# Ordering on the SP queue between the Pool engine's weight sums for the paired input projections and the first output-weight loads into the shared raw-weight buffer

A Trainium2 kernel in raw Bass, reviewed for correctness before it was run.

## The reference

~~~python
import math
import jax
import jax.numpy as jnp
from jax import lax
import numpy as np
D_MODEL = 1024
BATCH = 1
SEQ = 128
DEPTH = 2
DEC_BATCH = 1
DEC_SEQ = 512
PAST_LEN = 128
GRID_W = 64
D_A = D_MODEL
FOURIER_GROUPS = 4
FOURIER_GROUP_DIM = D_A // FOURIER_GROUPS
D_B = D_MODEL
CONV_K = 3
FC_IN = 2 * D_A + 4 * D_B
SSD_EXPAND = 2
SSD_D_INNER = SSD_EXPAND * D_MODEL
SSD_HEAD_DIM = 64
SSD_HEADS = SSD_D_INNER // SSD_HEAD_DIM
SSD_GROUPS = 8
SSD_D_STATE = 128
SSD_CONV_DIM = SSD_D_INNER + 2 * SSD_GROUPS * SSD_D_STATE
SSD_IN = SSD_D_INNER + SSD_CONV_DIM + 2 * SSD_HEADS
CHUNK = 128
EPS = 1e-6
kernel_name = "hybrid_fourier_shortconv_ssd_diffusion_step"
def rmsnorm(x, g):
    xf = x.astype(jnp.float32)
    y = xf * lax.rsqrt(jnp.mean(xf * xf, axis=-1, keepdims=True) + EPS)
    return (y * g.astype(jnp.float32)).astype(x.dtype)
def dwconv3(u, w, rows, row_len):
    bsz, L, C = u.shape
    ug = u.reshape(bsz, rows, row_len, C)
    up = jnp.pad(ug, ((0, 0), (0, 0), (1, 1), (0, 0)))
    y = up[:, :, :-2] * w[0] + up[:, :, 1:-1] * w[1] + up[:, :, 2:] * w[2]
    return y.reshape(bsz, L, C)
def fc_mixer(h, w_in, conv_w, w_out, rows, row_len):
    bsz, L, _ = h.shape
    proj = h @ w_in
    u_a, z_a, b_b, c_b, v_b, z_b = jnp.split(proj, 6, axis=-1)
    ua = u_a.astype(jnp.float32).reshape(bsz, L, FOURIER_GROUPS, FOURIER_GROUP_DIM)
    y_a = jnp.fft.fftn(ua, axes=(1, 3), norm="ortho").real.reshape(bsz, L, D_A).astype(h.dtype)
    y_a = y_a * jax.nn.silu(z_a)
    y_b = b_b * dwconv3(c_b * v_b, conv_w, rows, row_len)
    y_b = y_b * jax.nn.silu(z_b)
    return jnp.concatenate([y_a, y_b], axis=-1) @ w_out
def ssd_scan(x, dt, a, b_in, c_in, h0):
    bsz, L, H, P = x.shape
    G, N = b_in.shape[2], b_in.shape[3]
    R = H // G
    nc = L // CHUNK
    xd = (x * dt[..., None]).reshape(bsz, nc, CHUNK, G, R, P)
    la_cum = jnp.cumsum((dt * a).reshape(bsz, nc, CHUNK, G, R), axis=2)
    bc = b_in.reshape(bsz, nc, CHUNK, G, N)
    cc = c_in.reshape(bsz, nc, CHUNK, G, N)
    causal = jnp.tril(jnp.ones((CHUNK, CHUNK), dtype=bool))[None, None, :, :, None, None]
    seg = la_cum[:, :, :, None] - la_cum[:, :, None, :]
    decay = jnp.exp(jnp.where(causal, seg, -jnp.inf))
    cb = jnp.einsum('bclgn,bcsgn->bclsg', cc, bc)
    y_diag = jnp.einsum('bclsgr,bcsgrp->bclgrp', decay * cb[..., None], xd)
    decay_to_end = jnp.exp(la_cum[:, :, -1:] - la_cum)
    st = jnp.einsum('bclgn,bclgr,bclgrp->bcgrpn', bc, decay_to_end, xd)
    chunk_decay = jnp.exp(la_cum[:, :, -1])
    def step(hc, inp):
        st_c, dec_c = inp
        return hc * dec_c[..., None, None] + st_c, hc
    h_final, h_in = lax.scan(step, h0.reshape(bsz, G, R, P, N),
                             (jnp.swapaxes(st, 0, 1), jnp.swapaxes(chunk_decay, 0, 1)))
    h_in = jnp.swapaxes(h_in, 0, 1)
    y_off = jnp.einsum('bclgn,bcgrpn,bclgr->bclgrp', cc, h_in, jnp.exp(la_cum))
    y = (y_diag + y_off).reshape(bsz, L, H, P)
    return y, h_final.reshape(bsz, H, P, N)
def ssd_mixer(h, w_in, conv_w, conv_b, dt_bias, a_log, d_skip, norm_g, w_out, h0_f, h0_b):
    bsz, L, _ = h.shape
    proj = h @ w_in
    z = proj[..., :SSD_D_INNER]
    xbc = proj[..., SSD_D_INNER:SSD_D_INNER + SSD_CONV_DIM]
    dt_raw = proj[..., SSD_D_INNER + SSD_CONV_DIM:]
    xbc = jax.nn.silu(dwconv3(xbc, conv_w, 1, L) + conv_b).astype(jnp.float32)
    xs = xbc[..., :SSD_D_INNER].reshape(bsz, L, SSD_HEADS, SSD_HEAD_DIM)
    bs = xbc[..., SSD_D_INNER:SSD_D_INNER + SSD_GROUPS * SSD_D_STATE].reshape(bsz, L, SSD_GROUPS, SSD_D_STATE)
    cs = xbc[..., SSD_D_INNER + SSD_GROUPS * SSD_D_STATE:].reshape(bsz, L, SSD_GROUPS, SSD_D_STATE)
    dt = jax.nn.softplus(dt_raw.astype(jnp.float32).reshape(bsz, L, 2, SSD_HEADS)
                         + dt_bias.astype(jnp.float32))
    a = -jnp.exp(a_log.astype(jnp.float32))
    y_f, hf = ssd_scan(xs, dt[:, :, 0], a[0], bs, cs, h0_f.astype(jnp.float32))
    flip = lambda t: jnp.flip(t, axis=1)
    y_b, hb = ssd_scan(flip(xs), flip(dt[:, :, 1]), a[1], flip(bs), flip(cs), h0_b.astype(jnp.float32))
    y = y_f + flip(y_b) + d_skip.astype(jnp.float32)[:, None] * xs
    y = y.reshape(bsz, L, SSD_D_INNER) * jax.nn.silu(z.astype(jnp.float32))
    yg = y.reshape(bsz, L, SSD_GROUPS, SSD_D_INNER // SSD_GROUPS)
    yg = yg * lax.rsqrt(jnp.mean(yg * yg, axis=-1, keepdims=True) + EPS)
    y = yg.reshape(bsz, L, SSD_D_INNER) * norm_g.astype(jnp.float32)
    return y.astype(h.dtype) @ w_out, hf.astype(h.dtype), hb.astype(h.dtype)
def trunk(x, cond, rows, row_len, h0, w_mod, b_mod, norm_g, fc_w_in, fc_conv_w, fc_w_out,
          ssd_w_in, ssd_conv_w, ssd_conv_b, ssd_dt_bias, ssd_a_log, ssd_d, ssd_norm_g,
          ssd_w_out, final_norm_g):
    cond_act = jax.nn.silu(cond)
    states = []
    for layer in range(DEPTH):
        shift, scale, gate = jnp.split(cond_act @ w_mod[layer] + b_mod[layer], 3, axis=-1)
        hm = rmsnorm(x, norm_g[layer]) * (1 + scale[:, None]) + shift[:, None]
        i = layer // 2
        if layer % 2 == 0:
            out = fc_mixer(hm, fc_w_in[i], fc_conv_w[i], fc_w_out[i], rows, row_len)
        else:
            out, hf, hb = ssd_mixer(hm, ssd_w_in[i], ssd_conv_w[i], ssd_conv_b[i], ssd_dt_bias[i],
                                    ssd_a_log[i], ssd_d[i], ssd_norm_g[i], ssd_w_out[i],
                                    h0[:, i, 0], h0[:, i, 1])
            states.append(jnp.stack([hf, hb], axis=1))
        x = x + gate[:, None] * out
    return rmsnorm(x, final_norm_g), jnp.stack(states, axis=1)
def setup_inputs(seed: int = 0) -> dict:
    key = jax.random.key(seed)
    ks = jax.random.split(key, 24)
    nrm = lambda k, shape, s: jax.random.normal(k, shape, jnp.float32) * s
    ne = (DEPTH + 1) // 2
    no = DEPTH // 2
    dt0 = jnp.exp(jax.random.uniform(ks[14], (no, 2, SSD_HEADS), jnp.float32,
                                     minval=math.log(1e-3), maxval=math.log(1e-1)))
    return {
        "x_prompt": nrm(ks[0], (BATCH, SEQ, D_MODEL), 1.0),
        "x_sample": nrm(ks[1], (DEC_BATCH, DEC_SEQ, D_MODEL), 1.0),
        "state_ssm": nrm(ks[2], (DEC_BATCH, no, 2, SSD_HEADS, SSD_HEAD_DIM, SSD_D_STATE), 0.3),
        "c": nrm(ks[3], (DEC_BATCH, D_MODEL), 1.0),
        "c_ctx": nrm(ks[4], (D_MODEL,), 1.0),
        "w_mod": nrm(ks[5], (DEPTH, D_MODEL, 3 * D_MODEL), D_MODEL ** -0.5),
        "b_mod": nrm(ks[6], (DEPTH, 3 * D_MODEL), 0.02),
        "norm_g": 1.0 + nrm(ks[7], (DEPTH, D_MODEL), 0.02),
        "fc_w_in": nrm(ks[8], (ne, D_MODEL, FC_IN), D_MODEL ** -0.5),
        "fc_conv_w": nrm(ks[9], (ne, CONV_K, D_B), CONV_K ** -0.5),
        "fc_w_out": nrm(ks[10], (ne, D_A + D_B, D_MODEL), (D_A + D_B) ** -0.5),
        "ssd_w_in": nrm(ks[11], (no, D_MODEL, SSD_IN), D_MODEL ** -0.5),
        "ssd_conv_w": nrm(ks[12], (no, CONV_K, SSD_CONV_DIM), CONV_K ** -0.5),
        "ssd_conv_b": nrm(ks[13], (no, SSD_CONV_DIM), 0.02),
        "ssd_dt_bias": dt0 + jnp.log(-jnp.expm1(-dt0)),
        "ssd_a_log": jnp.log(jax.random.uniform(ks[15], (no, 2, SSD_HEADS), jnp.float32, minval=1.0, maxval=16.0)),
        "ssd_d": 1.0 + nrm(ks[16], (no, SSD_HEADS), 0.1),
        "ssd_norm_g": 1.0 + nrm(ks[17], (no, SSD_D_INNER), 0.02),
        "ssd_w_out": nrm(ks[18], (no, SSD_D_INNER, D_MODEL), SSD_D_INNER ** -0.5),
        "final_norm_g": 1.0 + nrm(ks[19], (D_MODEL,), 0.02),
    }
def reference(x_prompt, x_sample, state_ssm, c, c_ctx, w_mod, b_mod, norm_g, fc_w_in, fc_conv_w,
              fc_w_out, ssd_w_in, ssd_conv_w, ssd_conv_b, ssd_dt_bias, ssd_a_log, ssd_d,
              ssd_norm_g, ssd_w_out, final_norm_g):
    params = (w_mod, b_mod, norm_g, fc_w_in, fc_conv_w, fc_w_out, ssd_w_in, ssd_conv_w,
              ssd_conv_b, ssd_dt_bias, ssd_a_log, ssd_d, ssd_norm_g, ssd_w_out, final_norm_g)
    h0_ctx = jnp.zeros((x_prompt.shape[0],) + state_ssm.shape[1:], x_prompt.dtype)
    y_prompt, new_state_ssm = trunk(x_prompt, c_ctx[None, :], 1, x_prompt.shape[1], h0_ctx, *params)
    rows = x_sample.shape[1] // GRID_W
    y_sample, _ = trunk(x_sample, c, rows, GRID_W, state_ssm, *params)
    return (y_prompt, y_sample, new_state_ssm)
_drawn_inputs = setup_inputs
def setup_inputs(seed=0):
    import zlib
    import numpy as np
    out = dict(_drawn_inputs(seed))
    spreads = {}
    factors = {'ssd_d': 4.353, 'ssd_norm_g': 6.856, 'final_norm_g': 2.801}
    for name, (base, spread) in spreads.items():
        noise = np.random.default_rng([zlib.crc32(name.encode()), seed]).standard_normal(out[name].shape)
        drawn = base * np.exp(spread * noise) if base else spread * noise
        out[name] = jnp.asarray(drawn.astype(out[name].dtype))
    for name, factor in factors.items():
        out[name] = (out[name] * factor).astype(out[name].dtype)
    return out
~~~

## The kernel before

This version failed with a data race:

~~~text
RaceCondition: Single-core race (core 0)
WRITE(raw_w) without proper synchronization with prior op READ(raw_w) which is Pool instruction #145, but this WRITE is only synchronized with Pool instructions through #144. The current op is SDMA packets on HWDGE queue of SP (qSPDynamicHW) engines 0,1,2,3,4,5,6,7,8,9,10,11,12,13,14,15 (#121 on engine 0).
Prior Instruction I-12749 :  PL TensorTensor wait:S[w_sums]>=86 out=[dt.float32@raw_w_set+2560:[[4096, 128], [1, 512]]] in=[dt.float32@raw_w_set+512:[[4096, 128], [1, 512]], dt.float32@raw_w_set+1024:[[4096, 128], [1, 512]]] op=AluOpType.subtract  update:S[w_sums]++1
Current Instruction I-327 :  SP DMACopy wait:S[lo_ready]>=153 out=[dt.float32@raw_w_set:[[4096, 128], [512, 2], [1, 512]]] in=[dt.float32@in_fc_w_out_dram_set:[[1024, 128], [131072, 2], [1, 512]]] queue=qSPDynamicHW mode=Copy oob_is_err=True cce_op=AluOpType.bypass single_packet=False ant_dge_precooked=True  update:S[landed0]+=16
~~~

Parts that the change does not touch are left out, as marked.

~~~python
from contextlib import ExitStack
import concourse.bass as bass
from concourse import mybir
F32 = mybir.dt.float32
F32R = mybir.dt.float32r
ALU = mybir.AluOpType
ACT = mybir.ActivationFunctionType
P = 128
D = 1024
KT = D // P
LAT, CTX = 512, 128
TOK = LAT + CTX
NT = TOK // P
SEGS = ((0, LAT), (LAT, TOK))
HALF = TOK // 2
FC_IN = 6 * D
UNIT = 1024
RING = 4
EPS = 1e-6
N_PLAIN = 4
PAIRS = range(2, 24)
PARTS = 7
N_OUT = 16
OUT0 = 160
IN1 = OUT0 + N_OUT
G = 8
UPG = 6
OUT1 = IN1 + G * UPG
UNITS = OUT1 + N_OUT
SKIPPED = OUT0 // 4 - 1
HEADS = 32
DI = 2048
SSD_IN = 6208
# ... lines 34 to 41 left out
def build_step(nc, A, outs):
    y_prompt, y_sample, new_state = outs
    mod_scr = nc.dram_tensor("mod_scr", (4, 2, D), F32, kind="Internal").ap()
    x1_scr = nc.dram_tensor("x1_scr", (P, NT * D), F32, kind="Internal").ap()
    l_scr = nc.dram_tensor("l_scr", (64, TOK), F32, kind="Internal").ap()
    y_scr = nc.dram_tensor("y_scr", (P, 16, TOK), F32, kind="Internal").ap()
# ... lines 48 to 52 left out
    with ctx:
        def sb(name, shape, dt=F32):
            return ctx.enter_context(nc.sbuf_tensor(name, shape, dt))
        def sem(name):
            return ctx.enter_context(nc.semaphore(name))
        PS = ctx.enter_context(nc.psum_tensor("PS", [P, 8, 512], F32))
# ... lines 59 to 80 left out
        with nc.sbuf_tensor("under", [P, 20480], F32), nc.sbuf_tensor("s_ops", [P, 5120], F32R) as s_ops:
            pass
        NBIG = 26500
        big = sb("big", [P, NBIG])
        def carve(off, *dims):
# ... lines 86 to 89 left out
            v = big[:, off:off + n]
            if len(dims) == 2:
                return v.rearrange("p (a b) -> p a b", a=dims[0])
            if len(dims) == 3:
                return v.rearrange("p (a b c) -> p a b c", a=dims[0], b=dims[1])
            if len(dims) == 4:
                return v.rearrange("p (a b c d) -> p a b c d", a=dims[0], b=dims[1], c=dims[2])
            return v
# ... lines 98 to 110 left out
        HG = 129
# ... lines 112 to 179 left out
        GTW = 206
        GT = take(G, GTW)
        CPG = take(G, 16)
# ... lines 183 to 229 left out
        half_landed = [sem(f"half_landed{k}") for k in range(2)]
        w_sums = sem("w_sums")
        s_done, s_hi = sem("s_done"), sem("s_hi")
        modw_landed = [sem(f"modw_landed{t}") for t in range(2)]
# ... lines 234 to 334 left out
        RING_STEPS = (list(range(8)) + list(range(16, 24)), list(range(8, 16)) + list(range(24, 32)))
        SPLITS = (list(range(24)), RING_STEPS[1])
        SPLIT_BASE = (0, len(SPLITS[0]))
        TAIL = (range(8, 16), range(0, 8))
# ... lines 339 to 409 left out
        OUT_TILES = {2: 22, 4: 23, 9: 24, 10: 25, 11: 26, 12: 27, 13: 28, 14: 29, 15: 30, 16: 31}
# ... lines 411 to 494 left out
        TPAIR = (2, 4, 2, 4, 6)
# ... lines 496 to 694 left out
        PAIR_COLS = {n: pair_cols(n) for n in PAIRS}
        H0, H1 = slice(0, HALF), slice(HALF, TOK)
        B11, T2, B21, T3, T1, T4, B22 = range(PARTS)
        BANK = (0, 1, 2, 3, 0, 1, 2)
# ... lines 699 to 751 left out
        def part_hi(act, n, r):
# ... lines 753 to 758 left out
            else:
                act.wait_ge(w_sums, 4 * (n - 2) + {T1: 1, T2: 2, T4: 3, T3: 4}[r])
            act.activation(qhi[r], b22_raw[n % 2] if r == B22 else qraw[r], ACT.Copy).then_inc(hi_ready, 3 if (n, r) == (23, B22) else 1)
        def part_lo(dve, n, r):
# ... lines 763 to 765 left out
        def weights_pool(pool, n):
# ... lines 767 to 769 left out
            else:
                pool.wait_ge(lo_ready, pair_base(n - 1) + T1 + 1)
            pool.tensor_tensor(qraw[T1], qraw[T3], qraw[B11], ALU.subtract).then_inc(w_sums, 1)
            quarter_wait(pool, n, 1)
            pool.wait_ge(w_sums, 4 * n - 7)
            pool.tensor_tensor(qraw[T2], b22_raw[n % 2], qraw[T1], ALU.subtract).then_inc(w_sums, 1)
            if n > 2:
                pool.wait_ge(lo_ready, pair_base(n - 1) + T4 + 1)
            pool.wait_ge(w_sums, 4 * n - 6)
            pool.tensor_tensor(qraw[T4], qraw[T2], qraw[B21], ALU.subtract).then_inc(w_sums, 1)
            pool.tensor_tensor(qraw[T3], b22_raw[n % 2], qraw[T3], ALU.subtract).then_inc(w_sums, 1)
        def pair_dst(n):
            return {"u": ut, "za": sz_a, "c": cv_c, "v": cv, "b": cv_c, "zb": sz_b}[kind(n)]
# ... lines 783 to 987 left out
        MOD_TILE = {2: 0, 3: 2, 5: 5, 7: 8, 8: 11, 9: 12, 11: 13, 12: 14, 13: 15, 15: 16, 16: 17, 17: 18, 19: 19, 20: 20, 21: 21}
# ... lines 989 to 1125 left out
        MOD_LOADS = {2: (2,), 3: (3, 4), 4: (5, 6), 5: (7,), 6: (8, 9), 7: (10,), 8: (11, 12), 9: (13,), 10: (14,), 12: (15,), 13: (16,),
                     14: (17,), 16: (18,), 17: (19,), 18: (20,), 20: (21,), 21: (22,), 22: (23,)}
        def pair_pool(pool):
# ... lines 1129 to 1134 left out
            mod_load(pool, 1)
            for n in PAIRS:
                if n < 23:
                    weights_pool(pool, n + 1)
# ... lines 1139 to 1176 left out
        EL, DTO, WDT, DEC, DLT, NLB = 0, 8, 16, 24, 32, 36
# ... lines 1178 to 1359 left out
        TAP_RANGES = {0: ((0, 0, HALF - 1), (0, HALF - 1, HALF), (1, HALF, LAT - 1), (1, LAT, TOK - 1)),
                      2: ((0, 1, HALF), (1, HALF, HALF + 1), (1, HALF + 1, LAT), (1, LAT + 1, TOK))}
        BODY = {
# ... lines 1363 to 1384 left out
        LAST = {
# ... lines 1386 to 1403 left out
        PROLOGUE = """
# ... lines 1405 to 1409 left out
        class Body:
# ... lines 1411 to 1416 left out
            def steps(self, engine):
                for step in PROLOGUE if not self.ssd else BODY[engine] if self.proj else LAST[engine]:
                    name = step.rstrip("0123456789")
                    yield name, [int(d) for d in step[len(name):]]
            def unit(self, k):
                return 12 * self.i + (IN1 + 6 * (self.par + 1) + k), (6 * (self.par + 1) + k) % RING
# ... lines 1423 to 1660 left out
                    dve.scalar_tensor_tensor(out=sz[:, k, :], in0=zth[:, k % 2, :], scalar=1.0, in1=zs,
                                             op0=ALU.add, op1=ALU.mult).then_inc(proj_free, 1)
                elif ev == "lo":
                    split_lo(dve, B.split_unit(k), B.unit(k)[1])
                elif ev == "M":
                    cnt, slot = B.count2(k)
                    dve.wait_ge(lfb_landed[slot], 16 * cnt + 16)
                    if k >= 2:
                        dve.wait_ge(g_done, b0 + k - 1)
                    for h in range(4):
                        e = dve.scalar_tensor_tensor(out=ea[:, r, h, :], in0=lfb[:, slot, h, :], scalar=table(tab, DLT, 4)[:, k, h:h + 1],
                                                     in1=lfb[:, slot, 4 + h, :], op0=ALU.add, op1=ALU.min)
                    e.then_inc(m_done, 1)
                elif ev == "cbd":
                    dve.wait_ge(cbc_done, 2 * g + 2)
                    dve.tensor_tensor(cbj, cb, ident.unsqueeze(1).to_broadcast([P, NT, P]), ALU.mult).then_inc(cbj_done, 1)
                    dve.wait_ge(cbj_done, g + 1)
                    dve.tensor_reduce(cbd, cbj, mybir.AxisListType.X, ALU.add).then_inc(cbd_done, 1)
                    dve.wait_ge(cbd_done, g + 1)
                    dve.tensor_tensor(dx, cbd.unsqueeze(2).to_broadcast([P, NT, 4]), table(tab, DTO + 4, 4), ALU.mult).then_inc(dx_step, 1)
                    dve.wait_ge(dx_step, g + 1)
                    dve.tensor_tensor(dx, dx, tab[:, 200:204].unsqueeze(1).to_broadcast([P, NT, 4]), ALU.add).then_inc(dx_done, 1)
                elif ev == "G":
                    dve.wait_ge(dtm_done, b0 + k + 1)
                    dve.wait_ge(cbc_done, 2 * g + (1 if k < 4 else 2))
                    dve.tensor_tensor(wt[:, r, :, :], wt[:, r, :, :], cb[:, k, :].unsqueeze(1).to_broadcast([P, 4, P]), ALU.mult).then_inc(w_full, 1)
                    dve.wait_ge(w_full, b0 + k + 1)
                    dve.wait_ge(exp_done, b0 + k + 1)
                    if k >= 2:
                        dve.wait_ge(y_ready, b0 + k - 1)
                    dve.tensor_tensor(gm[:, r, :, :], ea[:, r, :, :], wt[:, r, :, :], ALU.mult).then_inc(g_done, 1)
                elif ev == "hup":
                    dve.wait_ge(st_ready, 3 * g + k + 1)
                    dve.wait_ge(hd_done, 3 * g + k + 1)
                    dve.tensor_tensor(hs[:, k + 1, :], PS[:, (4, 5, 4)[k], :], hd, ALU.add).then_inc(st_done, 1)
                elif ev == "yt":
                    dve.wait_ge(y_ready, b0 + k + 1)
                    if k >= 1:
                        dve.wait_ge(u_done, b0 + k)
                    dve.tensor_tensor(yo.rearrange("p (h q) -> p h q", h=8), PS[:, (6, 4)[k % 2], :].rearrange("p (h q) -> p h q", h=8),
                                      heads(EL, 8, k), ALU.mult).then_inc(t_done, 1)
                elif ev == "ya":
                    dve.wait_ge(u_done, b0 + k + 1)
                    dve.wait_ge(y_ready, b0 + k + 1)
                    if k >= 2:
                        dve.wait_ge(yn_done, b0 + k - 1)
                    dve.tensor_tensor(aa[:, r, :], PS[:, (7, 5)[k % 2], 0:256], uu[:, r, :], ALU.add).then_inc(a_step, 1)
                    dve.wait_ge(a_step, b0 + k + 1)
                    dve.tensor_tensor(aa[:, r, :], aa[:, r, :], sz[:, k, :], ALU.mult).then_inc(gz_done, 1)
        def ssd_pool(pool, B):
            g, n = B.g, B.n
            b0 = 5 * g
            tab = gt[:, B.par, :]
            ch = Chain(pool, pool_step, 8 * g)
            def xh(c):
                return xb[:, c, 0:256].rearrange("p (h q) -> p h q", h=4)
            def heads(col):
                return col.unsqueeze(2).to_broadcast([P, 4, 64])
            def hv(v):
                return v.rearrange("p (h q) -> p h q", h=4)
            if not B.ssd:
                return
            pool.wait_ge(grp_done, n)
            for ev, a in B.steps("Pool"):
                k = a[0]
                r = (B.par + k) % 2
                if ev == "xw":
                    pool.wait_ge(tok_done, b0 + (4 if k == 0 else 5))
                    for d in range(2):
                        c = (k, 3 - k)[d] if k < 3 else 4
                        e = pool.tensor_tensor(hv(xws[:, k, 256 * d:256 * d + 256]), xh(c), heads(table(tab, WDT + 4 * d, 4)[:, c, :]), ALU.mult)
                    e.then_inc(xw_done, 1)
                elif ev == "hd":
                    pool.wait_ge(*((hs0_done, g + 1) if k == 0 else (st_done, 3 * g + k)))
                    for d in range(2):
                        c = (k, 3 - k)[d]
                        e = pool.tensor_tensor(hv(hd[:, 256 * d:256 * d + 256]), hv(hs[:, k, 256 * d:256 * d + 256]),
                                               heads(table(tab, DEC + 4 * d, 4)[:, c, :]), ALU.mult)
                    e.then_inc(hd_done, 1)
                elif ev == "u":
                    if k < 4:
                        pool.wait_ge(t_done, 4 * g + k + 1)
                    if k >= 2:
                        pool.wait_ge(gz_done, b0 + k - 1)
                    if k == 0:
                        pool.wait_ge(dx_done, g + 1)
                    xd = pool.tensor_tensor(hv(uu[:, r, :]), xh(k), heads(dx[:, k, :]), ALU.mult)
                    if k == 4:
                        xd.then_inc(u_done, 1)
                    else:
                        ch.tick(xd)
                        ch.tick(pool.tensor_tensor(yo[:, 0:256], yo[:, 0:256], yo[:, 256:512], ALU.add))
                        ch.sync()
                        pool.tensor_tensor(uu[:, r, :], uu[:, r, :], yo[:, 0:256], ALU.add).then_inc(u_done, 1)
                elif ev == "rs":
                    pool.wait_ge(sqy_done, b0 + k + 1)
                    pool.tensor_tensor(ry[:, r:r + 1], ssy[:, r:r + 1], eps_col[:, :], ALU.add).then_inc(msy_done, 1)
                    pool.wait_ge(msy_done, b0 + k + 1)
                    pool.tensor_tensor(ry[:, r:r + 1], ry[:, r:r + 1], half_neg[:, :], ALU.pow).then_inc(ry_done, 1)
                elif ev == "grp":
                    more = (not B.static) or g + 2 < G
                    if not B.static or g + 1 < G:
                        pool.wait_ge(yt_done, b0 + 1)
                        pool.wait_ge(conv_done, 4 * g + 4)
                        groups_copy(pool, g + 1, g + 2 if more else None, 1 - B.par, B.par).then_inc(grp_done, 1)
        def ssd_sp(sp, B):
            g, n = B.g, B.n
            b0 = 5 * g
            for ev, a in B.steps("SP"):
                k = a[0]
                if ev == "ey":
                    early_sp(sp, k)
                    continue
                if ev == "dt":
                    dt_sp(sp, k)
                    continue
                if ev == "ld":
                    u, slot = B.unit(k)
                    sp.wait_ge(lo_ready, u + 3)
                    if B.static and n + 1 >= G:
                        out_load(sp, 1, k)
                    else:
                        ssd_load(sp, 2 * B.i + (B.par + 2), k, (slot + 6) % RING)
                elif ev == "lfb":
                    if B.static and g == G - 1 and k >= 3:
                        continue
                    sp.wait_ge(m_done, b0 + k + 1)
                    gg, c = (g, k + 2) if k < 3 else (g + 1, k - 3)
                    lfb_load(sp, gg, c, B.count2(k)[1])
                elif ev == "nst":
                    sp.wait_ge(sc_done, g + 1)
                    for d in range(2):
                        sp.dma_start(state_view(new_state, d, g)[:, 0], nst.rearrange("p (j n) -> p j n", j=4)[:, 2 * d:2 * d + 2, :]).then_inc(small_stored, 16)
                    if not (B.static and g + 1 == G):
                        sp.wait_ge(h_T, g + 1)
                        for d in range(2):
                            sp.dma_start(h0r[:, 2 * d:2 * d + 2, :], state_view(A["state_ssm"], d, g + 1)[:, 0]).then_inc(h0_landed, 16)
                elif ev == "yst":
                    _, r = B.count2(k)
                    sp.wait_ge(yt_done, b0 + k + 2)
                    sp.dma_start(y_scr[:, bass.ds(2 * g, 2), k * P:(k + 1) * P], ysb[:, r, :, :]).then_inc(y_stored[r], 16)
        def all_groups(eng, part):
            part(eng, Body(-1, 1, ssd=False))
            with eng.Fori(0, 3) as i:
                part(eng, Body(i, 0))
                part(eng, Body(i, 1))
            part(eng, Body(3, 0))
            part(eng, Body(3, 1, proj=False))
        PAR_DMAS = 6
        def quarter_loads(sp, n):
            pair = PAIR_COLS[n]
            for q, (slot, kt0, col) in enumerate(((0, 0, pair[0]), (2, 4, pair[0]), (3, 0, pair[1]), (6, 4, pair[1]))):
                if n == 2:
                    sp.wait_ge(lo_ready, slot // 2 + 1)
                elif q < 3:
                    sp.wait_ge(lo_ready, pair_base(n - 1) + slot + 1)
                elif n == 3:
                    sp.wait_ge(lo_ready, 4)
                else:
                    sp.wait_ge(lo_ready, pair_base(n - 2) + slot + 1)
                if q != 2 and n > (3 if q == 3 else 2):
                    sp.wait_ge(w_sums, 4 * (n - 4) + 4 if q == 3 else 4 * (n - 3) + (1, 3)[q])
                sp.dma_start((b22_raw[n % 2] if q == 3 else qraw[slot]).rearrange("p (k n) -> p k n", n=P),
                             fc_src[:, kt0:kt0 + 4, col:col + P]).then_inc(half_landed[q % 2], 16)
        def out_load(sp, layer, v):
            u = (OUT0, OUT1)[layer] + v
            w = (v + (4 if layer and v >= 8 else 0)) % 8
            sp.dma_start(raw_w[:, u % 4, :].rearrange("p (k n) -> p k n", k=2),
                         wout_src[layer][:, 2 * w:2 * w + 2, 512 * (v // 8):512 * (v // 8) + 512]).then_inc(landed[u % 4], 16)
        @block.sync
        def _(sp):
            xs = A["x_sample"][0].rearrange("(t p) d -> p t d", p=P)
            for t in range(NT):
                sp.dma_start(x[:, t, :], xs[:, t, :] if t < 4 else A["x_prompt"][0]).then_inc(x_landed[t], 16)
            sp.dma_start(praw[0:96, 0, :], A["ssd_conv_w"].rearrange("a k (t n) -> (a k t) n", n=P)).then_inc(par_landed, 16)
            sp.dma_start(praw[96:128, 0, :], A["ssd_conv_b"].rearrange("a (t n) -> (a t) n", n=P)).then_inc(par_landed, 16)
            sp.dma_start(praw[0:16, 1, :], A["norm_g"].rearrange("a (t n) -> (a t) n", n=P)).then_inc(par_landed, 16)
            sp.dma_start(praw[16:40, 1, :], A["fc_conv_w"].rearrange("a k (t n) -> (a k t) n", n=P)).then_inc(par_landed, 16)
            sp.dma_start(praw[40:56, 1, :], A["ssd_norm_g"].rearrange("a (t n) -> (a t) n", n=P)).then_inc(par_landed, 16)
            sp.dma_start(praw[56:72, 1, :], A["b_mod"].rearrange("a (t n) -> (a t) n", n=P)[0:16, :]).then_inc(par_landed, 16)
            def chunk_load(c):
                for t in range(KT):
                    if c == 1 and t % 4 == 0:
                        sp.wait_ge(wm_used, t // 4 + 1)
                    src = wm_src[0][:, t, 0:2 * D].rearrange("p (s n) -> p s n", s=2)[:, :, 512 * c:512 * c + 512]
                    sp.dma_start(wm[:, t], src).then_inc(wm_landed[2 * c + t // 4], 16)
            def first_load(u):
                col = (0, P, D, D + P)[u]
                sp.dma_start(raw_w[:, u, :], fc_src[:, :, col:col + P]).then_inc(landed[u], 16)
            chunk_load(0)
            first_load(0)
            first_load(1)
            first_load(2)
            chunk_load(1)
            first_load(3)
            sp.wait_ge(wm_used, 4)
            sp.dma_start(dft_g, A["dft_group"]).then_inc(dft_landed, 16)
            sp.dma_start(dft_l, A["dft_token"]).then_inc(dft_landed, 16)
            for n in PAIRS:
                quarter_loads(sp, n)
            for v in range(8):
                sp.wait_ge(lo_ready, pair_base(23) + 2 * v + 2 if v < 3 else OUT0 + v - 3)
                out_load(sp, 0, v)
            sp.wait_ge(unit_used, OUT0)
            sp.wait_ge(row_stored, 16)
            for c in range(2):
                sp.dma_start(gate0[:, c, :], mod_scr[0, c].partition_broadcast(P)).then_inc(gate_landed, 16)
            sp.wait_ge(yb_done, 8)
            sp.dma_start(x[:, 0:4, :], xs).then_inc(x_back, 16)
            sp.dma_start(x[:, 4, :], A["x_prompt"][0]).then_inc(x_back, 16)
            for v in range(8, N_OUT):
                sp.wait_ge(lo_ready, OUT0 + v - 3)
                out_load(sp, 0, v)
                if v == 11:
                    sp.wait_ge(row_stored, 48)
                    sp.dma_start(praw3[0:32, :], mod_scr[1:3].rearrange("k c (j n) -> (k c j) n", n=P)).then_inc(p3_landed, 16)
            table_sp(sp)
            params_sp(sp)
            for k in range(4):
                sp.wait_ge(lo_ready, IN1 + k - 3)
                ssd_load(sp, 0, k, k)
            sp.wait_ge(x_updated, 10)
            sp.dma_start(x1_scr[:, 0:4 * D], x[:, 0:4, :].rearrange("p t d -> p (t d)")).then_inc(y_stored[0], 16)
            sp.dma_start(x1_scr[:, 4 * D:5 * D], x[:, 4, :]).then_inc(y_stored[1], 16)
            for k in range(4, 6):
                sp.wait_ge(lo_ready, IN1 + k - 3)
                ssd_load(sp, 0, k, k % RING)
            all_groups(sp, ssd_sp)
            sp.wait_ge(y_ready, 5 * G)
            sp.wait_ge(u_done, 5 * G)
            for r in range(2):
                sp.wait_ge(y_stored[r], 16 + 16 * (18 - r))
            sp.dma_start(yT[:, 12:14, :], y_scr[:, 12:14, :]).then_inc(y_back[6], 16)
            sp.wait_ge(yt_done, 1 + 5 * G)
            sp.wait_ge(y_stored[0], 16 + 16 * 20)
            sp.wait_ge(y_stored[1], 16 + 16 * 20)
            sp.dma_start(yT[:, 14:16, :], y_scr[:, 14:16, :]).then_inc(y_back[7], 16)
            for v in range(8, N_OUT):
                sp.wait_ge(lo_ready, OUT1 + v - 3)
                out_load(sp, 1, v)
                if v == 9:
                    sp.wait_ge(yl_done, SPLIT_BASE[1] + 4)
                    sp.wait_ge(small_stored, 16 + 32 * G)
                    sp.dma_start(x[:, 0:4, :], x1_scr[:, 0:4 * D].rearrange("p (t d) -> p t d", d=D)).then_inc(x_back, 16)
                    sp.dma_start(x[:, 4, :], x1_scr[:, 4 * D:5 * D]).then_inc(x_back, 16)
                if v == 10:
                    sp.wait_ge(row_stored, 64)
                    for c in range(2):
                        sp.dma_start(gate[:, c, :], mod_scr[3, c].partition_broadcast(P)).then_inc(gate_landed, 16)
                    sp.dma_start(yT[:, 8:12, :], y_scr[:, 8:12, :]).then_inc(y_back[5], 16)
                if v == 12:
                    sp.dma_start(fin_g, A["final_norm_g"].partition_broadcast(P)).then_inc(fg_landed, 16)
            for t in range(NT):
                sp.wait_ge(fin_done, t + 1)
                dst = y_sample[0].rearrange("(t p) d -> p t d", p=P)[:, t, :] if t < 4 else y_prompt[0]
                sp.dma_start(dst, x[:, t, :]).then_inc(stored, 16)
            sp.wait_ge(stored, 16 * NT)
        @block.tensor
        def _(pe):
            start_pe(pe)
            fourier_first_pe(pe)
            for n in PAIRS:
                pair_pe(pe, n)
                if n < 8 and n % 2:
                    dft_pe(pe, n // 2)
            out_pe(pe, 0)
            first_units_pe(pe)
            ssd_pe(pe, Body(-1, 1, ssd=False))
            for g in range(G):
                ssd_pe(pe, Body(g // 2, g % 2, proj=g < G - 1))
            pe.wait_ge(yt_done, 1 + 5 * G)
            out_pe(pe, 1)
        @block.scalar
        def _(act):
            act.dma_start(cst[:, :], A["consts"]).then_inc(cst_landed, 16)
            act.dma_start(cond[:, 0, :], A["c"].rearrange("a (p t) -> (a p) t", t=KT)).then_inc(cond_landed, 16)
            act.dma_start(cond[:, 1, :], A["c_ctx"].rearrange("(p t) -> p t", t=KT)).then_inc(cond_landed, 16)
            act.wait_ge(ones_ready, 1)
            act.activation(cond_first, ones[:, 0:1], ACT.Silu)
            norm_act(act)
            split_hi(act, 0, 0)
            mod_copy_act(act, 0)
            split_hi(act, 1, 1)
            for k in range(4):
                h_act(act, k)
            split_hi(act, 2, 2)
            mod_copy_act(act, 1)
            for k in range(4, KT):
                h_act(act, k)
            split_hi(act, 3, 3)
            fourier_first_act(act)
            for n in PAIRS:
                pair_act(act, n)
                if n < 8 and n % 2:
                    dft_act(act, n // 2)
            out_act(act, 0)
            dt_weights_act(act)
            tail_act(act)
            all_groups(act, ssd_act)
            out_act(act, 1)
            for t in range(NT):
                act.wait_ge(x_updated, 15 + t + 1)
                if t >= 2:
                    act.wait_ge(sq_done, 10 + t - 1)
                act.activation(sq_junk[:, t % 2, :], x[:, t, :], ACT.Square, accum_out=ssq[:, 10 + t:11 + t]).then_inc(sq_done, 1)
        @block.vector
        def _(dve):
            dve.memset(ones[:, :], 1.0).then_inc(ones_ready, 1)
            for t in range(4):
                norm_dve_tile(dve, 0, xn, t)
                if t == 2:
                    dve.wait_ge(pool_set, 1)
                    dve.wait_ge(cond_ready, 1)
                    dve.tensor_copy(condp.rearrange("p t c -> p c t")[:, 0:2, :], cond[:, :, :]).then_inc(cond_padded, 1)
            dve.wait_ge(par_T, 1)
            dve.tensor_scalar(par1[:, :], PS[:, 6, 0:P], 0.5, None, ALU.mult).then_inc(par_ready, 1)
            dve.tensor_copy(par2[:, :], PS[:, 6, P:P + 72]).then_inc(par_ready, 1)
            norm_dve_tile(dve, 0, xn, 4)
            split_lo(dve, 0, 0)
            dve.wait_ge(par_ready, 2)
            ss_dve(dve, 0)
            h_dve(dve, 0)
            split_lo(dve, 2, 2)
            ss_dve(dve, 1)
            h_dve(dve, 1)
            split_lo(dve, 3, 3)
            fourier_first_dve(dve)
            for n in PAIRS:
                pair_dve(dve, n)
            out_dve(dve, 0)
            dt_weights_dve(dve)
            tail_dve(dve)
            all_groups(dve, ssd_dve)
            out_dve(dve, 1)
            dve.wait_ge(fg_landed, 16)
            for t in range(NT + 1):
                if t < NT:
                    residual(dve, 1, 1, t)
                if t >= 1:
                    dve.wait_ge(rstd_done, 10 + t)
                    dve.scalar_tensor_tensor(out=x[:, t - 1, :], in0=x[:, t - 1, :], scalar=rstd[:, 9 + t:10 + t], in1=fin_g,
                                             op0=ALU.mult, op1=ALU.mult).then_inc(fin_done, 1)
        @block.gpsimd
        def _(pool):
            pool.memset(condp, 0.0).then_inc(pool_set, 1)
            pool.memset(half_neg[:, :], -0.5).then_inc(pool_set, 1)
            pool.memset(eps_col[:, :], EPS).then_inc(pool_set, 1)
            pool.wait_ge(pool_set, 3)
            norm_pool(pool, 0)
            h_pool(pool)
            pair_pool(pool)
            tail_pool(pool)
            pool.wait_ge(cpg_ready, 1)
            groups_copy(pool, None, 0, 0, 0).then_inc(cp0_ready, 1)
            pool.wait_ge(tables_ready, 1)
            pool.wait_ge(tab_act, 6)
            groups_copy(pool, 0, None, 0, 0)
            groups_copy(pool, None, 1, 0, 1).then_inc(grp_done, 1)
            all_groups(pool, ssd_pool)
            norm_pool(pool, 2)
def constants():
    import numpy as np
    r = np.arange(P)
    tri = [np.eye(P), r[:, None] <= r[None, :], r[:, None] >= r[None, :]]
    tri.append(r[:, None] % 32 == np.arange(2)[None, :])
    consts = np.concatenate([np.asarray(t, np.float64) for t in tri], 1)
    k = np.arange(256)
    th = 2 * np.pi * ((k[:, None] * k[None, :]) % 256) / 256
    half = np.arange(P + 1)
    sin_half = np.sin(th)[:, half]
    sin_half[:, [0, P]] = 0
    grp = np.concatenate([np.cos(th)[:, half], sin_half], 1) / 16
    grp = grp.reshape(2, P, 2 * (P + 1)).transpose(1, 0, 2)
    tok = []
    for f in (np.cos, lambda t: -np.sin(t), np.sin):
        for q in range(4):
            th = 2 * np.pi * ((r[:, None] * (4 * r[None, :] + q)) % LAT) / LAT
            tok.append(f(th) / np.sqrt(LAT))
    th = 2 * np.pi * ((r[:, None] * r[None, :]) % CTX) / CTX
    tok += [np.cos(th) / np.sqrt(CTX), -np.sin(th) / np.sqrt(CTX), np.sin(th) / np.sqrt(CTX)]
    tok = np.stack(tok, 1)
    return {"consts": consts.astype(np.float32), "dft_group": grp.astype(np.float32), "dft_token": tok.astype(np.float32)}
_INS = ["x_prompt", "x_sample", "state_ssm", "c", "c_ctx", "w_mod", "b_mod", "norm_g", "fc_w_in", "fc_conv_w", "fc_w_out",
        "ssd_w_in", "ssd_conv_w", "ssd_conv_b", "ssd_dt_bias", "ssd_a_log", "ssd_d", "ssd_norm_g", "ssd_w_out", "final_norm_g"]
_OUTS = [(1, CTX, D), (1, LAT, D), (1, 1, 2, HEADS, 64, P)]
def kernel(**inputs):
    import numpy as _np
    import concourse.bacc as _bacc
    from concourse.bass_utils import run_bass_kernel_spmd as _run
    nc = _bacc.Bacc("TRN2", target_bir_lowering=False, num_devices=1)
    arrays, args = {}, {}
    given = {name: _np.ascontiguousarray(inputs[name]) for name in _INS}
    given.update(constants())
    for name, a in given.items():
        arrays[f"in_{name}_dram"] = a
        args[name] = nc.dram_tensor(f"in_{name}_dram", a.shape, mybir.dt.from_np(a.dtype), kind="ExternalInput").ap()
    outs = [nc.dram_tensor(f"out_{i}_dram", shape, F32, kind="ExternalOutput").ap() for i, shape in enumerate(_OUTS)]
    build_step(nc, args, outs)
    r = _run(nc, [arrays], core_ids=[0])
    return tuple(r.results[0][f"out_{i}_dram"] for i in range(len(_OUTS)))
~~~

## The change

The input projection of the Fourier/short-convolution layer works on pairs of weight column blocks. Pool forms four sums per pair in the eight 512-wide pieces of `raw_w`, and the same buffer then serves as a four-slot ring for the output weights. The change makes the SP queue wait, after the last pair's quarter loads, until Pool has finished all its weight sums. The eight early output-weight loads keep their per-slot `lo_ready` waits and follow that new wait.

~~~diff
--- before.py
+++ after.py
@@ -1857,8 +1857,9 @@
             sp.dma_start(dft_g, A["dft_group"]).then_inc(dft_landed, 16)
             sp.dma_start(dft_l, A["dft_token"]).then_inc(dft_landed, 16)
             for n in PAIRS:
                 quarter_loads(sp, n)
+            sp.wait_ge(w_sums, 4 * len(PAIRS))
             for v in range(8):
                 sp.wait_ge(lo_ready, pair_base(23) + 2 * v + 2 if v < 3 else OUT0 + v - 3)
                 out_load(sp, 0, v)
             sp.wait_ge(unit_used, OUT0)
~~~

## The check

The check is the build for the chip, then a run in the instruction-level simulator with its race detector on. The run must end, and the outputs must be finite and agree with the reference within bounds. The ways it can end:

A. it passes
B. a data race: two accesses to the same memory (SBUF, PSUM or DRAM) that nothing orders, a PSUM bank conflict among them
C. a semaphore race: a wait that different increments can meet, or an increment or clear that is not ordered with a wait and can change what the wait sees
D. deadlock or hang: instructions wait on each other for ever, whether the build finds the cycle, the simulator stops, or the run times out
E. NaN or inf turns up in an output or on the way
F. wrong values: finite, but they differ from the reference by more than the check allows
G. a read of memory that was never written or still holds another tile's data, or an access out of bounds
H. the build refuses the kernel: no space, an operand or instruction that the hardware rules do not allow, or a check of the builder such as low-precision accumulation
I. the chip stops the program with an error

## The review, before the run

**The reported race.** The failing DMA is `out_load(sp, 0, 0)`. It has u = 160, so it writes ring slot 0, which is `qraw` pieces 0 (`B11`) and 1 (`T2`). The Pool instruction writes offset 2560 (piece 5, `T4`) and reads offsets 512 and 1024 (`T2`, `B21`). That is the third sum of pair 23: `4 * n - 6` is 86.

The old wait was `lo_ready >= 153`, with `pair_base(23)` = 151. It proves that DVE has taken `T2`. DVE follows ACT's `T2` copy, which waited for `w_sums` 4·21+2 = 86. So SP knew of Pool only through the second sum, which matches "through #144".

**Count of the new wait.** `PAIRS` is range(2, 24), 22 pairs, so the wait is 88.
- `weights_pool` makes four increments per call.
- The loop calls it for 3..23. The call for 2 lies in lines not shown, but the waits `4 * n - 7` and `4 * n - 6` fit only if pair 2 supplies increments 1 to 4.
- Pair 23 therefore runs from 85 to 88, and 88 follows its last sum. ACT's own wait for the last `T3` is also 4·21+4 = 88.
- Every visible increment of `w_sums` is by Pool in program order, so 88 has a single meaning.

**Deadlock.** The wait stands after all `quarter_loads`, so every operand of pair 23 has already been issued. Pool's remaining waits need `lo_ready` from pair 22, quarter landings and its own earlier sums. None needs an output load. In the old program SP could pass 153 only after sum 86, so at most two more Pool instructions are added to its wait.

**Each early load against all users of its pieces.**
- v=0, pieces 0 and 1: DVE through 153. Pool reads `B11` for `T1` and `T2` for `T4`, both covered by 88.
- v=1, pieces 2 and 3: `lo_ready` 155 covers `B21` and `T3`. Pool's `T4` read and in-place `T3` write are covered by 88.
- v=2, pieces 4 and 5: `lo_ready` 157 covers `T1` and `T4`. Pool's `T2` sum reads `T1`, covered.
- v=3, pieces 6 and 7, apparently the two `b22_raw` buffers: `lo_ready` 160 is the end of pair 23. Pool's last read of `b22_raw` is the `T3` sum, increment 88.
- v=4..7 wait for `OUT0 + v - 3`, the lo split of the reused slot. Pool has no part there.

**Quarter loads of earlier pairs.** Piece 0 waits for `4 * (n - 3) + 1`, the `T1` sum that read `B11`. Piece 2 waits for `+ 3`, the `T4` sum. Piece 3 has no `w_sums` wait, but `lo_ready` for `T3` comes after ACT's wait for the fourth sum. `b22_raw` waits for all sums of pair n-2. No hole here.

**`half_landed`.** Each semaphore takes two DMAs per pair. The next pair's loads wait for a lo split of the present pair, so a wait for both landings is not ambiguous, provided `quarter_wait` waits for both. That function is not shown, but the old run reached the last pair without a complaint.

**`landed` counts.** `SKIPPED` = 39, and unit 160 gives 41 − 39 = 2, or 32. That is the first plain load plus this one. Unit 176 gives 6: one plain, four output, one SSD load.

**Values and build.** No operand, shape or arithmetic changes. A wait with an immediate on SP already occurs twice in a row in `quarter_loads`, so the build has nothing new to refuse.

**Least trusted.** The old run stopped at the start of the output projection, so the log clears nothing after it. The SSD loop in particular reuses `dx`, `yo`, `uu` and `lfb` across groups, with step orders in `BODY` and `LAST` that are not shown. The visible waits (`u_done` before `ya`, `gz_done` before the next `uu`, `lo_ready, u + 3` before a ring load) look complete. A second, unrelated race there is the main way to fail.

Chances: A 0.73, B 0.14, C 0.03, D 0.02, E 0.01, F 0.04, G 0.01, H 0.01, I 0.01.

Forecast: A

## The result

The version passed the check. It also gave the right result on a Trainium2 chip.

## Why

The run before the change decides the main point. It differs from this version by one wait and failed on one pair of accesses. Pool instruction #145 reads `raw_w` at offsets 512 and 1024, and the first output load overwrites offsets 0 to 1023. With `sp.wait_ge(w_sums, 4 * len(PAIRS))` in front of that load, the run is clean.

**Why the old wait fell short.** The load for v = 0 waited for `lo_ready >= 153`. That value shows that DVE has split `T2` of pair 23. The split follows ACT's copy, which waits for `w_sums` 4·21 + 2 = 86, the sum that writes `T2`. The report agrees: it says the write is ordered through #144. But `T2` has a second reader, `pool.tensor_tensor(qraw[T4], qraw[T2], qraw[B21], ALU.subtract)`. Its increment is number 87, which the old wait did not require.

**Why 88 is enough.** `PAIRS` has 22 members and each `weights_pool` call adds four, so the last call ends at 88. Each increment fires when its own instruction completes. The Trainium skill's "GPSIMD Engine Reference" says completion covers all eight cores, with reads drained and writes landed. SP cannot see 88 until all 88 sums are done, and #145 is among them. That pair 2 also supplies four increments is inferred from `4 * n - 7`; the run ending confirms that 88 is reached.

**The other early loads.** These seem to have been ordered already. The load for v = 1 waits for `lo_ready` 155, the split of `T3`. ACT's copy of `T3` waits for `w_sums` 4·21 + 4 = 88. SP executes in order, so every later load inherits that. `part_lo` is not printed, but if the split of `T3` follows ACT's copy, as the report shows for `T2`, the hole was the first load alone, and a wait for 87 there should have closed it (not run).

**Why it does not hang.** The wait stands after `quarter_loads(sp, n)` for every pair, so the raw inputs of pair 23 are already issued. The old wait already needed sum 86, so SP now waits for two more Pool instructions at most. Both are in the same call. Their waits are `pair_base(n - 1) + T4 + 1`, a `lo_ready` value of pair 22 and so below the 153 needed anyway, and a `w_sums` value Pool has produced itself.

**Slips that would have broken it (not run).**
- `4 * (len(PAIRS) - 1)` gives 84, which is weaker than what 153 already implied, so the same race would return.
- 89 is never reached in the lines printed, so SP would stop there for ever.
- Moved in front of `quarter_loads(sp, 23)`, the wait would close a cycle. In SP's code order the wait for 88 would come first and the loads of pair 23 after it. In Pool's code order the sums of pair 23 come after waits for those loads. SP would wait for Pool, and Pool for SP.

**The rest of the kernel.** The old run stopped at the first output-weight load. The passing run is what clears the code after it, the SSD loop included. That shows that the detector found no unordered access on the path run, but not which line orders each pair of accesses there, since the step lists are left out. What the extra wait costs in time is not shown.

## On a chip

A simulator pass leaves open whether the chip's activation tables are accurate enough: "ScalarE: Activation LUTs" in the Trainium skill gives loose budgets, 400 ulp for exp, and nothing shown says how the simulator evaluates these functions. Here the chip run gave the right result; the output it was compared with and the margin are not shown.

## The review in hindsight

The forecast was right. The deciding step was the count: "Pair 23 therefore runs from 85 to 88, and 88 follows its last sum", together with matching the reported instruction to the third sum of pair 23 by its offsets and its wait for 86. The check against deadlock also held, because it compared the new wait with what 153 already implied.

One point was left loose. For v = 1 and v = 2 the review credits the new wait, "Pool's `T4` read and in-place `T3` write are covered by 88". The printed line for ACT's copy of `T3` indicates that `lo_ready` 155 already carried 88, so only the load for v = 0 seems to have been exposed. This does not change the verdict.

The 0.14 for a second race was reasonable, since the earlier run said nothing about code after its stop.

## What to carry to other kernels

When a buffer is handed to a new writer, list every reader and writer of each piece, including engines that read it to compute another piece; a signal that one consumer is done covers a consumer on another engine only as far as a chain of waits links them. Where a counting wait on a reader's own semaphore is added, check which instruction carries each increment and check the total: count calls times increments per call. Then check that the wait stands after every load the awaited engine still needs from the same queue. A race report that stops the run, as here, names one conflict, so the code after it must be traced as if untested.
